# A change to a kernel

A Trainium2 kernel in raw Bass. Each change is traced through the code before it is run; then its result is given, and at the end why.

## The inputs

From the reference program:

~~~python
D_MODEL = 1024
BATCH = 1
SEQ = 512
DEPTH = 2
GRID_W = 64
CTX_LEN = 256
BRANCH_W = D_MODEL // 2
N_BRANCH = 3
M_HEADS = 4
M_DV = BRANCH_W // M_HEADS
M_DQK = M_DV // 2
M_CHUNK = 128
M_INIT = -1e30
POOL_GROUPS = 4
POOL_GC = BRANCH_W // POOL_GROUPS
POOL_WINDOWS = (2, 4, 8, 16)
NA_HEADS = 8
NA_DH = BRANCH_W // NA_HEADS
NA_KH = 8
NA_KW = 16
N_EXPERTS = 16
EXPERT_FF = D_MODEL
EC_FACTOR = 2
ROPE_BASE = 10000.0
RMS_EPS = 1e-6
N_MOD = 6
SPLIT_SIZES = (M_HEADS * M_DQK, M_HEADS * M_DQK, M_HEADS * M_DV, M_HEADS * M_DV, 4 * M_HEADS,
               POOL_GROUPS * POOL_GC, NA_HEADS * NA_DH, NA_HEADS * NA_DH, NA_HEADS * NA_DH,
               N_BRANCH * D_MODEL)
PROJ_W = sum(SPLIT_SIZES)
kernel_name = 'hybrid_mlstm_pool_natten_ecmoe_dit'
_drawn_inputs = setup_inputs
def setup_inputs(seed: int = 0) -> dict:
    key = jax.random.key(seed)
    ks = jax.random.split(key, 20)
    f32 = jnp.float32
    def nrm(k, shape, scale):
        return jax.random.normal(k, shape, f32) * scale
    D = D_MODEL
    lin = jnp.linspace(3.0, 6.0, M_HEADS, dtype=f32)
    gb_base = jnp.zeros((4, M_HEADS), f32).at[1].set(lin).at[3].set(lin)
    return {
        'x': nrm(ks[0], (BATCH, SEQ, D), 1.0),
        'c': nrm(ks[1], (BATCH, D), 1.0),
        'ctx': nrm(ks[2], (BATCH, CTX_LEN, D), 1.0),
        'c_ctx': nrm(ks[3], (D,), 1.0),
        'norm_gain': 1.0 + nrm(ks[4], (DEPTH, 4, D), 0.05),
        'ada_w': nrm(ks[5], (DEPTH, D, N_MOD * D), 0.5 * D ** -0.5),
        'ada_b': nrm(ks[6], (DEPTH, N_MOD * D), 0.02),
        'w_in': nrm(ks[7], (DEPTH, D, PROJ_W), D ** -0.5),
        'mlstm_gate_bias': gb_base[None] + nrm(ks[8], (DEPTH, 4, M_HEADS), 0.1),
        'pool_w': nrm(ks[9], (DEPTH, POOL_GROUPS, POOL_GC, POOL_GC), POOL_GC ** -0.5),
        'pool_scale': 1.0 + nrm(ks[10], (DEPTH, BRANCH_W), 0.1),
        'na_rpb': nrm(ks[11], (DEPTH, NA_HEADS, 2 * NA_KH - 1, 2 * NA_KW - 1), 0.1),
        'w_branch': nrm(ks[12], (DEPTH, N_BRANCH, BRANCH_W, D), BRANCH_W ** -0.5),
        'w_out': nrm(ks[13], (DEPTH, D, D), D ** -0.5),
        'router_w': nrm(ks[14], (DEPTH, D, N_EXPERTS), D ** -0.5),
        'w_gate': nrm(ks[15], (DEPTH, N_EXPERTS, D, EXPERT_FF), D ** -0.5),
        'w_up': nrm(ks[16], (DEPTH, N_EXPERTS, D, EXPERT_FF), D ** -0.5),
        'w_down': nrm(ks[17], (DEPTH, N_EXPERTS, EXPERT_FF, D), EXPERT_FF ** -0.5),
    }
def setup_inputs(seed=0):
    import zlib
    import numpy as np
    out = dict(_drawn_inputs(seed))
    spreads = {}
    factors = {'na_rpb': 3.789}
    for name, (base, spread) in spreads.items():
        noise = np.random.default_rng([zlib.crc32(name.encode()), seed]).standard_normal(out[name].shape)
        drawn = base * np.exp(spread * noise) if base else spread * noise
        out[name] = __import__('jax').numpy.asarray(drawn.astype(out[name].dtype))
    for name, factor in factors.items():
        out[name] = (out[name] * factor).astype(out[name].dtype)
    return out
~~~

## The kernel

This version passes the check below. Parts that the changes do not touch are left out, as marked.

~~~python
import concourse.bass as bass
from concourse import mybir
from contextlib import ExitStack
F32 = mybir.dt.float32
U32 = mybir.dt.uint32
ALU = mybir.AluOpType
ACT = mybir.ActivationFunctionType
AX = mybir.AxisListType
D, S, CTX, DEPTH = 1024, 512, 256, 2
TOK = S + CTX
P = 128
KD = D // P
LT, CT = S // P, CTX // P
NT = LT + CT
BW = D // 2
KB = BW // P
MH, DV, DK = 4, 128, 64
NH, DH = 8, 64
GW, ROWS = 64, 8
# ... lines 20 to 22 left out
NE, FF = 16, 1024
# ... lines 24 to 27 left out
RPW = 64
LCOL, CCOL = 8, 8 + S + 8
CI, CU, CL, CMF, CMB, CNM, CED, CCOS, CSIN = 0, 128, 256, 384, 512, 640, 768, 832, 1088
CW = 1344
def constants():
# ... lines 33 to 51 left out
    half = DK // 2
# ... lines 53 to 62 left out
def build(nc, A, out):
    ctx = ExitStack()
    with ctx:
        def sb(name, width, dt=F32, parts=P):
            return ctx.enter_context(nc.sbuf_tensor(name, [parts, width], dt))
        made = {}
        def sem(name):
            if name not in made:
                made[name] = ctx.enter_context(nc.semaphore(name))
            return made[name]
# ... lines 73 to 75 left out
        x_sb = sb("x_sb", NT * D)[:, :].rearrange("p (t d) -> p t d", t=NT)
        ring_lo = sb("ring_lo", 3 * SLOT)
        ZW = 29000
# ... lines 79 to 85 stand in the diff
            ap = area[0:parts, off:off + width]
            return ap.rearrange(pattern, **k) if pattern else ap
        ident = cst[:, CI:CI + P]
        tri_f, tri_b = cst[:, CU:CU + P], cst[:, CL:CL + P]
        mask_d = [cst[:, CMF:CMF + P], cst[:, CMB:CMB + P]]
        at = [0]
# ... lines 92 to 104 stand in the diff
        ss, rstd, = sm(NT), sm(NT)
        gw = sm(KD * 16, "p (k n) -> p k n", k=KD)
# ... lines 107 to 149 left out
        prT = [cut(zone, o + 512 * i, None, 512) for i in range(2)]; o += 1024
# ... lines 151 to 156 stand in the diff
        pB = cut(zone, o, "p (g t) -> p g t", 4 * PADW, g=4); o += 4 * PADW
# ... lines 158 to 169 left out
        affn = cut(zone, 24600, "p (t e) -> p t e", NT * NE, t=NT)
        affT = cut(zone, 24700, None, TOK, parts=NE)
# ... lines 172 to 190 stand in the diff
        v_dram = [dram(f"v_dram{l}", (S, BW)) for l in range(DEPTH)]
        xn_dram = [dram(f"xn_dram{l}", (TOK, D)) for l in range(DEPTH)]
        moe_dram = [dram(f"moe_dram{l}", (TOK, D)) for l in range(DEPTH)]
        units, filled = {}, [0] * 6
        def add(key, src, slot, pat, **k):
            filled[slot] += 1
            units[key] = (src, slot, filled[slot], pat, k)
        w_in, ada, wbr, wout = A["w_in"], A["ada_w"], A["w_branch"], A["w_out"]
        def kn512(w, c):
            return w[:, c:c + 512].rearrange("(k p) n -> p k n", p=P)
        moe_base = []
        for l in range(DEPTH):
            n = [0]
# ... lines 204 to 214 stand in the diff
                    nxt(("bg", b, j), kn512(w_in[l], C_BG + D * b + 512 * j))
# ... lines 216 to 219 left out
            for s in range(6):
                filled[s] += NE
# ... lines 222 to 230 stand in the diff
            return sem(f"w_ready{s}")
        released = {}
# ... lines 233 to 238 left out
        def TW(l):
            return P * nt(l)
        def streams(l):
# ... lines 242 to 247 stand in the diff
            us = [("L", hg, b, h4) for hg in range(2) for b in range(NB) for h4 in range(4)]
# ... lines 249 to 253 left out
        def _(pe):
            mm, tr = nc.tensor.matmul, nc.tensor.transpose
            def unit(key):
                src, slot, count, _, _ = units[key]
                pe.wait_ge(w_ready(slot), 16 * count)
# ... lines 259 to 264 stand in the diff
                ph = NPH * l
# ... lines 266 to 282 stand in the diff
                        if k == 0:
# ... lines 284 to 298 left out
                            pe.wait_ge(sem("proj_out"), l * PER["proj_out"] + g - 7)
# ... lines 300 to 302 left out
                        i.then_inc(sem("proj"), 1)
                    released[l, name] = ("proj", l * PER["proj"] + g)
                pe.wait_ge(sem("proj_out"), l * PER["proj_out"] + g - 7)
# ... lines 306 to 310 left out
                i.then_inc(sem("proj"), 1)
# ... lines 312 to 338 left out
                for st in range(6):
# ... lines 340 to 345 stand in the diff
                            a_rows(bank(0), r, c).then_inc(sem("m_arow"), 1)
# ... lines 347 to 352 left out
                                pe.wait_ge(sem("m_C"), l * PER["m_C"] + 2 * st + r - 1)
# ... lines 354 to 371 left out
                        if st < 5:
                            pe.wait_ge(sem("m_vw"), l * PER["m_vw"] + 2 * st + r + 1)
                            if 2 * st + r:
                                pe.wait_ge(sem("m_C"), l * PER["m_C"] + 2 * st + r)
                            for h in range(MH):
                                q0 = 64 * (h % 2)
# ... lines 378 to 383 stand in the diff
                    if t >= 2:
# ... lines 385 to 387 left out
                    i.then_inc(sem("oproj"), 1)
# ... lines 389 to 402 left out
                            pe.wait_ge(sem("np_out"), l * PER["np_out"] + g - 3)
# ... lines 404 to 408 left out
                        i.then_inc(sem("np"), 1)
# ... lines 410 to 412 left out
                    pe.wait_ge(sem("np_out"), l * PER["np_out"] + g - 3)
# ... lines 414 to 416 left out
                    i.then_inc(sem("np"), 1)
# ... lines 418 to 420 left out
                def scores(n):
# ... lines 422 to 426 left out
                    sp = bank(n % 2)
# ... lines 428 to 495 left out
                        pe.wait_ge(sem("mg_free"), l * PER["mg_free"] + bi * KD + (f + 1))
# ... lines 497 to 504 left out
                        i.then_inc(sem("mg_mm"), 1)
# ... lines 506 to 538 left out
                for t in range(nt(l)):
                    i = tr(PS[1][0:NE, t * P:(t + 1) * P], affn[:, t, :], ident)
# ... lines 541 to 548 stand in the diff
                    pe.sem_inc(sem("pe_turn"), 1)
                    for k in range(KD):
# ... lines 551 to 585 stand in the diff
        def _(act):
            A_ = nc.scalar.activation
            n_link = [0]
            def link(ins):
# ... lines 590 to 601 stand in the diff
                        link(A_(junk, src[:, t, :], ACT.Square, accum_out=ss[:, t:t + 1]))
                    act.drain()
                    A_(ss[:, 0:tiles], ss[:, 0:tiles], ACT.Sqrt, bias=epsc, scale=1.0 / D).then_inc(sem(f"{tag}_ss{l}"), 1)
                def norm_cols(tag, tiles, dst, which):
                    act.wait_ge(sem(f"{tag}_rstd{l}"), 1)
                    for t in range(0, tiles, 2):
                        A_(xn[:, t, :], x_sb[:, t, :], ACT.Copy, scale=rstd[:, t:t + 1]).then_inc(sem(f"{tag}_xn{l}"), 1)
                    for k in range(KD):
                        act.wait_ge(sem(f"{tag}_T{l}"), k + 1)
                        A_(dst[:, k, 0:S], PS[k % 4][:, 0:S], ACT.Identity, bias=cS[which][:, k, 0:1],
                           scale=cA[which][:, k, 0:1]).then_inc(sem(f"{tag}_colL{l}"), 1)
                if first:
                    act.wait_ge(sem("x_in"), 32)
# ... lines 615 to 620 left out
                        act.wait_ge(sem("proj"), l * PER["proj"] + g + 1)
                        if name == "qk":
                            A_(qk_tm[:, t, 0:256], bank(g % 8)[:, 0:256], ACT.Copy, scale=DK ** -0.5)
                            A_(qk_tm[:, t, 256:512], bank(g % 8)[:, 256:512], ACT.Copy).then_inc(sem("proj_out"), 1)
                        else:
                            A_(v_ext[:, t, :, 0:DV], bank(g % 8).rearrange("p (h n) -> p h n", h=MH), ACT.Copy)\
                                .then_inc(sem("proj_out"), 1)
# ... lines 628 to 642 left out
                for st in range(6):
                    for r in range(2):
                        c = (FW, BWD)[r][st]
                        if c < nt(l):
                            act.wait_ge(sem("m_dm"), l * PER["m_dm"] + u + 1)
                            A_(dmat, dmat, ACT.Exp).then_inc(sem("m_D"), 1)
# ... lines 649 to 654 stand in the diff
                    if t:
                        act.wait_ge(sem("hfin"), l * PER["hfin"] + t)
                    A_(osig, bank(t % 2), ACT.Sigmoid).then_inc(sem("osig"), 1)
                    act.wait_ge(sem("hss"), l * PER["hss"] + t + 1)
                    A_(hss, hss, ACT.Sqrt, bias=epsc, scale=1.0 / DV).then_inc(sem("hroot"), 1)
# ... lines 660 to 665 left out
                    act.wait_ge(sem("np"), l * PER["np"] + g + 1)
                    A_(knT[:, f, :], PS[g % 4][:, 0:TOK], ACT.Copy).then_inc(sem("np_out"), 1)
                    g += 1
                for f in range(KB):
                    act.wait_ge(sem("np"), l * PER["np"] + g + 1)
# ... lines 671 to 674 left out
                        .then_inc(sem("np_out"), 1)
                    g += 1
                for t in range(NT):
                    act.wait_ge(sem("np"), l * PER["np"] + g + 1)
# ... lines 679 to 681 left out
                        A_(vstage[t % 2], PS[g % 4][:, 0:512], ACT.Copy).then_inc(sem("np_out"), 1)
                    else:
                        A_(vctx[:, t - LT, :], PS[g % 4][:, 0:512], ACT.Copy).then_inc(sem("np_out"), 1)
# ... lines 685 to 717 left out
                        act.wait_ge(sem("mg_mm"), l * PER["mg_mm"] + bi * KD + (f + 1))
                        act.wait_ge(sem("mg_free"), l * PER["mg_free"] + bi * KD + (f + 1))
                        A_(sg[f % 2][:, 0:TW(l)], PS[(f % 2) * 2 + 1][:, 0:TW(l)], ACT.Sigmoid).then_inc(sem("mg_sg"), 1)
# ... lines 721 to 727 left out
                for t in range(nt(l)):
# ... lines 729 to 731 left out
                    A_(ss[:, t:t + 1], ss[:, t:t + 1], ACT.Sqrt, bias=epsc, scale=1.0 / D).then_inc(sem("yss"), 1)
# ... lines 733 to 736 left out
                A_(aexp[:, 0:nt(l)], aexp[:, 0:nt(l)], ACT.Exp).then_inc(sem("aexp"), 1)
                phase_end(act, ph + 12)
# ... lines 739 to 756 stand in the diff
                squares("n3", nt(l), xn)
        @block.vector
        def _(dve):
            V = nc.vector
            n_link = [0]
            def link(ins):
# ... lines 763 to 786 stand in the diff
                    dve.wait_ge(sem(f"{tag}_ss{l}"), 1)
                    link(V.reciprocal(rstd[:, 0:tiles], ss[:, 0:tiles]))
                    dve.sem_inc(sem(f"{tag}_rstd{l}"), 1)
# ... lines 790 to 801 left out
                    dve.wait_ge(sem("proj_out"), l * PER["proj_out"] + t + 1)
# ... lines 803 to 815 left out
                dve.wait_ge(sem("proj"), l * PER["proj"] + 13)
# ... lines 817 to 873 left out
                for st in range(6):
                    for r in range(2):
# ... lines 876 to 882 left out
                                .then_inc(sem("m_dm"), 1)
                            dve.wait_ge(sem("m_s"), l * PER["m_s"] + u + 1)
                            dve.wait_ge(sem("m_D"), l * PER["m_D"] + u + 1)
# ... lines 886 to 899 left out
                        if st < 5:
                            dve.wait_ge(sem("m_kv"), l * PER["m_kv"] + 2 * st + r + 1)
                            for q in range(2):
                                V.tensor_tensor(Cdec[64 * q:64 * q + 64], Cst[64 * q:64 * q + 64, r],
                                                xp2[64 * q:64 * q + 64, r, c, q::2].unsqueeze(2).to_broadcast([64, 2, 129]),
                                                ALU.mult)
# ... lines 906 to 911 stand in the diff
                        dve.wait_ge(sem("mtr"), l * PER["mtr"] + t)
                    hs = hsum[:, t, :].rearrange("p (h n) -> p h n", h=MH)
                    link(V.tensor_tensor(htmp, hsum[:, t, :], hsum[:, t, :], ALU.mult))
                    V.tensor_reduce(hss, htmp.rearrange("p (h n) -> p h n", h=MH), AX.X, ALU.add).then_inc(sem("hss"), 1)
# ... lines 916 to 923 left out
                ng = len(us) // 4
                def fin(grp):
                    kind, hg, b, _ = us[grp * 4]
                    dve.wait_ge(sem("a_otr"), l * PER["a_otr"] + grp + 1)
                    src = bank(6)[:, 0:256]
                    if kind == "L":
                        dst = brT[:, 2, 2 * hg:2 * hg + 2, 0:S].rearrange("p f (r b q) -> p f r b q", r=ROWS, b=NB)[:, :, :, b, ::-1]
                        src = src.rearrange("p (f r q) -> p f r q", f=2, r=ROWS)
                    else:
                        dst = brT[:, 2, 2 * hg:2 * hg + 2, S + b * P:S + (b + 1) * P]
                        src = src.rearrange("p (f q) -> p f q", f=2)
# ... lines 935 to 944 left out
                for n, (kind, hg, b, h4) in enumerate(us):
                    dve.wait_ge(sem("a_s"), l * PER["a_s"] + n + 1)
                    sp = bank(n % 2)
# ... lines 948 to 984 left out
                for gi, w in enumerate(WINDOWS):
                    src = (pA, pB)[gi % 2]
# ... lines 987 to 992 left out
                dve.drain().then_inc(sem("mg_free"), 2)
                with dve.Fori(0, 3) as bi:
                    for f in range(KD):
                        dve.wait_ge(sem("mg_sg"), l * PER["mg_sg"] + bi * KD + (f + 1))
                        dve.wait_ge(sem("mg_tfree"), l * PER["mg_tfree"] + bi * KD + (f + 1))
                        V.tensor_tensor(mtmp[f % 2][:, 0:TW(l)], sg[f % 2][:, 0:TW(l)], PS[(f % 2) * 2][:, 0:TW(l)],
                                        ALU.mult).then_inc(sem("mg_free"), 1)
# ... lines 1000 to 1016 left out
                dve.wait_ge(sem("aexp"), l * PER["aexp"] + 1)
# ... lines 1018 to 1023 left out
                for s, t0, cnt in streams(l):
                    rows = affT[:, t0:t0 + cnt]
                    for j in range(cnt // 64):
# ... lines 1027 to 1030 left out
                        if j < cnt // 64 - 1:
                            link(V.match_replace(rows, tv[:, o8:o8 + 8], rows, -1.0))
# ... lines 1033 to 1044 stand in the diff
                    ps = PS[0][:, :].rearrange("p (k c) -> p k c", k=KD)
# ... lines 1046 to 1052 left out
                    i.then_inc(sem("xeT"), 1)
                dve.drain().then_inc(sem("hid"), 1)
                dve.wait_ge(sem("xe_T"), l * PER["xe_T"] + 1)
# ... lines 1056 to 1075 stand in the diff
                link(V.reciprocal(rstd[:, 0:n_t], ss[:, 0:n_t]))
# ... lines 1077 to 1080 left out
                dve.sem_inc(sem(f"x_done{l}"), 1)
        @block.gpsimd
        def _(pool):
            G = nc.gpsimd
            pool.wait_ge(sem("const_in"), 16)
            for l in range(DEPTH):
                ph = NPH * l
                first = l == 0
# ... lines 1089 to 1096 left out
                            pool.wait_ge(sem("m_kv"), l * PER["m_kv"] + 2 * st + r)
                        G.tensor_tensor(vws, v_ext[:, c], xp1[:, r, c, :].unsqueeze(2).to_broadcast([P, MH, 129]), ALU.mult)\
                            .then_inc(sem("m_vw"), 1)
# ... lines 1100 to 1102 left out
                    pool.wait_ge(sem("np_out"), l * PER["np_out"] + 2 * KB + t + 1)
# ... lines 1104 to 1107 left out
                def load_tables(hg):
                    for r in range(ROWS):
                        src = A["rpb"]
                        src = bass.AP(src.tensor, src.offset + (l * NH + hg * 4) * 15 * RPW + (7 - r) * RPW,
# ... lines 1112 to 1144 left out
                pool.drain().then_inc(sem("mg_tfree"), 2)
                with pool.Fori(0, 3) as bi:
                    for f in range(KD):
                        pool.wait_ge(sem("mg_free"), l * PER["mg_free"] + bi * KD + (f + 3))
                        G.tensor_tensor(acc[:, f, 0:TW(l)], acc[:, f, 0:TW(l)], mtmp[f % 2][:, 0:TW(l)], ALU.add)\
                            .then_inc(sem("mg_tfree"), 1)
# ... lines 1151 to 1156 left out
                ns = nslot[l]
# ... lines 1158 to 1161 left out
                                         bass.IndirectOffsetOnAxis(ap=icur[0:ns, 0:1], axis=0)).then_inc(sem("xe_in"), 16)
                gather()
                pool.drain().then_inc(sem("ig_free"), 1)
                pool.wait_ge(sem("icur"), l * PER["icur"] + 1)
                gather()
                with pool.Fori(0, NE) as e:
                    pool.wait_ge(sem("icur"), l * PER["icur"] + e + 2)
                    pool.sem_inc(sem("pool_turn"), 1)
                    gather()
# ... lines 1171 to 1179 stand in the diff
                    .then_inc(sem("moe_in"), 16)
                phase_end(pool, ph + 13)
        @block.sync
        def _(sp):
            last = [None] * 6
            def load(key):
                src, slot, count, _, _ = units[key]
                if last[slot]:
                    sp.wait_ge(sem(last[slot][0]), last[slot][1])
# ... lines 1189 to 1197 stand in the diff
                        (48, 96, A["ada_b"][l].rearrange("(k p) -> k p", p=P)),
# ... lines 1199 to 1207 stand in the diff
                    .then_inc(sem("gw_in"), 16)
                for t in range(NT):
                    sp.dma_start(moe_dram[l][t * P:(t + 1) * P, :], A["zeros"]).then_inc(sem("zero_out"), 16)
# ... lines 1211 to 1222 stand in the diff
                        sp.wait_ge(sem(last[s][0]), last[s][1])
                    elif s == 3:
                        sp.wait_ge(sem("phase"), 4 * (NPH * l + 10))
                    expert_unit(0, s)
# ... lines 1227 to 1234 stand in the diff
            sp.wait_ge(sem(f"x_done{DEPTH - 1}"), 1)
            sp.dma_start(out[0].rearrange("(t p) d -> p t d", p=P), x_sb[:, 0:LT, :]).then_inc(sem("out"), 16)
            sp.wait_ge(sem("out"), 16)
# ... lines 1238 to 1256 left out
~~~

## The check

Each version is built for the chip and then run in the instruction-level simulator with its race detector on. The run must end, and the outputs must be finite and agree with the reference within bounds. A version can fail by a data race, a semaphore race, a deadlock, NaN or inf, wrong values, a read of memory that it has not written, or a refusal by the build. The simulator fills memory that was never written with NaN and refuses most reads of bytes that still belong to an earlier tile.

## Change 1, to the kernel above

~~~diff
--- before.py
+++ after.py
@@ -79,7 +79,7 @@
         zone = sb("zone", ZW)
         cst = sb("cst", CW)
         ones = sb("ones", P)
-        small = sb("small", 2600)
+        small = sb("small", 2960)
         def slot_ap(s):
             return ring_lo[:, s * SLOT:(s + 1) * SLOT] if s < 3 else zone[:, (s - 3) * SLOT:(s - 2) * SLOT]
         def cut(area, off, pattern=None, width=None, parts=P, **k):
@@ -92,13 +92,13 @@
         def sm(width, pattern=None, **k):
             o = at[0]
             at[0] += width
-            assert at[0] <= 2600
+            assert at[0] <= 2960
             return cut(small, o, pattern, width, **k)
         NP_ROWS = 100
         stage = [sm(P) for _ in range(DEPTH)]
         pcol = [sm(NP_ROWS) for _ in range(DEPTH)]
-        csil = sm(16)
-        modc = sm(96, "p (m s) -> p m s", m=48)
+        csil = sm(KD * 32, "p (k m) -> p k m", k=KD)
+        modc = [sm(96, "p (m s) -> p m s", m=48) for _ in range(DEPTH)]
         cA = [sm(16, "p (k s) -> p k s", k=KD) for _ in range(2)]
         cS = [sm(16, "p (k s) -> p k s", k=KD) for _ in range(2)]
         cG = [sm(16, "p (k s) -> p k s", k=KD) for _ in range(2)]
@@ -151,6 +151,7 @@
         o_tm = [cut(zone, o + 256 * i, None, 256) for i in range(2)]; o += 512
         vstage = [cut(zone, o + 512 * i, None, 512) for i in range(2)]; o += 1024
         assert o <= ZW, o
+        modr = cut(zone, 26900, "p (u n) -> p u n", 1536, u=12)
         o = Z0
         pu = cut(zone, o, "p (g t) -> p g t", 4 * PADW, g=4); o += 4 * PADW
         pA = cut(zone, o, "p (g t) -> p g t", 4 * PADW, g=4); o += 4 * PADW
@@ -172,19 +173,22 @@
         tv = cut(zone, 25500, None, 96, parts=NE)
         ti = cut(zone, 25600, None, 96, parts=NE).bitcast(U32)
         tif = cut(zone, 25700, None, 96, parts=NE)
-        gval = cut(zone, 25800, None, NE)
-        gidx = cut(zone, 25820, None, NE + 2).bitcast(U32)
-        icur = cut(zone, 25840, None, 1).bitcast(U32)
-        iprev = cut(zone, 25842, None, 1).bitcast(U32)
-        gcur = cut(zone, 25841, None, 1)
-        aexp = cut(zone, 25850, "p (t e) -> p t e", NT * NE, t=NT)
-        asum, arec = cut(zone, 25950, None, NT), cut(zone, 25960, None, NT)
+        gidx = cut(zone, 25800, None, NE + 2).bitcast(U32)
+        icur = cut(zone, 25820, None, 1).bitcast(U32)
+        twide = cut(zone, 26100, "p (x g n) -> p x g n", 512, parts=NE, x=2, g=2)
+        gval = cut(zone, 25822, "p (g e) -> p g e", 2 * NE, g=2)
+        sidx = cut(zone, 25854, "p (g e) -> p g e", 2 * NE, g=2).bitcast(U32)
+        gcur = cut(zone, 25886, None, 2)
+        iprev = cut(zone, 25888, None, 2).bitcast(U32)
+        aexp = cut(zone, 25900, "p (t e) -> p t e", NT * NE, t=NT)
+        asum, arec = cut(zone, 26000, None, NT), cut(zone, 26010, None, NT)
         xe = cut(zone, 18432, None, 1024)
         xeT = cut(zone, 19456, "p (k c) -> p k c", 768, k=KD)
-        gsil = cut(zone, 20224, None, 384)
-        hid = cut(zone, 20608, "p (f c) -> p f c", 768, f=KD)
-        yfm = cut(zone, 21376, "p (f c) -> p f c", 768, f=KD)
-        ytm = cut(zone, 22144, None, 1024)
+        gsil = cut(zone, 20224, None, 768)
+        hidm = cut(zone, 20992, None, 768)
+        hidL = cut(zone, 21760, "p (b g m) -> p b g m", 512, b=4, g=2)
+        hidC = cut(zone, 22272, "p (b g m) -> p b g m", 256, b=2, g=4)
+        ytm = cut(zone, 22528, None, 768)
         PS = [ctx.enter_context(nc.psum_tensor(f"ps{i}", [P, 1024], F32)) for i in range(4)]
         def bank(j):
             return PS[j // 2][:, (j % 2) * 512:(j % 2) * 512 + 512]
@@ -204,11 +208,15 @@
             def nxt(key, src):
                 add((l,) + key, src, n[0] % 3, None)
                 n[0] += 1
-            for j in range(12):
-                nxt(("ada", j), kn512(ada[l], 512 * j))
+            if l == 0:
+                for j in range(12):
+                    nxt(("ada", 0, j), kn512(ada[0], 512 * j))
             for name, c in (("qk", C_QK), ("v", C_V), ("o", C_O), ("kn", C_KN), ("qn", C_QN), ("vn", C_VN),
                             ("pu", C_PU)):
                 nxt((name,), kn512(w_in[l], c))
+                if name == "v" and l + 1 < DEPTH:
+                    for j in range(12):
+                        nxt(("ada", l + 1, j), kn512(ada[l + 1], 512 * j))
             for b in range(3):
                 nxt(("wb", b), wbr[l, b].rearrange("(k p) n -> p k n", p=P))
                 for j in range(2):
@@ -222,9 +230,9 @@
         PER = dict(hss=6, hroot=6, fabs=1, ga=1, gexp=1, gsum=1, lf=1, logit=1, aff=1, afftr=1, asub=1, aexp=1, top=1,
                    toptr=1, softp=1, moe_in=16, xn_out=16, m_C0=1, pu=1, pw_in=16, arow=12, amax=12,
                    qk_tr=6, qkT=6, m_arow=12, m_s=12, m_qc=12, m_sd=12, m_sdt=12, m_sdT=12, m_num=12, m_h=12,
-                   m_dm=12, m_D=12, m_kv=10, m_vw=10, m_C=10, ada_done=12, mg_mm=24, mg_sg=24, mg_free=26,
-                   mg_tfree=26, unit_done=96, gsil=32, hid=33, icur=17, iprev=16, ig_free=17, xe_T=17, xeT=17, y_T=16,
-                   yfm=32, ytm=17, xe_in=288, y_added=256, proj=13, proj_out=12, np=14, np_out=14, oproj=6,
+                   m_dm=12, m_D=12, m_kv=10, m_vw=10, m_C=10, mg_mm=24, mg_sg=24, mg_free=26,
+                   mg_tfree=26, unit_done=96, gsil=16, hid=17, hid_T=16, hidL=16, icur=17, iprev=16, ig_free=17, xe_T=17, xeT=17, y_T=16,
+                   yfm=32, ytm=17, xe_in=288, y_added=512, proj=13, proj_out=12, np=14, np_out=14, oproj=6,
                    osig=6, hfin=6, mT=6, mtr=6, tab_in=256, a_bm=32, a_s=48, a_exp=48, a_max=48, a_tr=48,
                    a_pT=48, a_pv=48, a_o=12, a_otr=12, a_fin=12, pup=4, pin=4, pmap=4, y=6, yss=6, y_free=8)
         def w_ready(s):
@@ -242,6 +250,7 @@
             return [(0, 0, S)] + ([(1, S, CTX)] if l == 0 else [])
         def both():
             return [(0, 0, S), (1, S, CTX)]
+        SETS = [[(0, 0, 64, 2, 0), (1, 64, 32, 4, 512)], [(0, 0, 64, 2, 0)]]
         nslot = [96, 64]
         FW, BWD = [4, 5, 0, 1, 2, 3], [5, 4, 3, 2, 1, 0]
         def att_units(l):
@@ -259,6 +268,21 @@
                 return slot_ap(slot)
             def k8(w):
                 return w.rearrange("p (k n) -> p k n", k=KD)
+            def ada_unit(l, la, j, b):
+                w = k8(unit((l, "ada", la, j)))
+                for k in range(KD):
+                    for q in range(4):
+                        i = mm(bank(b)[32 * q:32 * q + 32, (j % 4) * P:(j % 4 + 1) * P], csil[:, k, :],
+                               w[:, k, q * P:(q + 1) * P], start=(k == 0 and j % 4 == 0), stop=(k == KD - 1),
+                               skip_group_check=True)
+                i.then_inc(sem("ada_done"), 1)
+                released[l, "ada", la, j] = ("ada_done", 12 * la + j + 1)
+            def ada_columns(la, banks):
+                for j in range(12):
+                    if j % 4 == 0:
+                        pe.wait_ge(sem("ada_rows"), 3 * la + j // 4 + 1)
+                    i = tr(bank(banks[j // 4])[:, (j % 4) * P:(j % 4 + 1) * P], modr[:, j, :], ident)
+                i.then_inc(sem("ada_T"), 1)
             pe.wait_ge(sem("const_in"), 16)
             pe.wait_ge(sem("ones_set"), 1)
             for l in range(DEPTH):
@@ -266,17 +290,15 @@
                 first = l == 0
                 if l:
                     pe.wait_ge(sem(f"growS1_{l - 1}"), 1)
-                pe.wait_ge(sem("stage_in"), 80 * (l + 1))
-                tr(bank(0)[:, 0:NP_ROWS], stage[l][0:NP_ROWS, :], ident[0:NP_ROWS, 0:NP_ROWS]).then_inc(sem("stage_T"), 1)
-                pe.wait_ge(sem("csil"), 1)
-                for j in range(12):
-                    w = k8(unit((l, "ada", j)))
-                    for c in range(4):
-                        for k in range(KD):
-                            i = mm(bank(1)[:, (j * 4 + c) * 2:(j * 4 + c) * 2 + 2], w[:, k, c * P:(c + 1) * P],
-                                   csil[:, k::8], start=(k == 0), stop=(k == KD - 1))
-                    i.then_inc(sem("ada_done"), 1)
-                    released[l, "ada", j] = ("ada_done", l * PER["ada_done"] + j + 1)
+                else:
+                    pe.wait_ge(sem("stage_in"), 80 * DEPTH)
+                    for j in range(DEPTH):
+                        i = tr(bank(0)[:, j * P:j * P + NP_ROWS], stage[j][0:NP_ROWS, :], ident[0:NP_ROWS, 0:NP_ROWS])
+                    i.then_inc(sem("stage_T"), 1)
+                    pe.wait_ge(sem("csil"), 1)
+                    for j in range(12):
+                        ada_unit(0, 0, j, 1 + j // 4)
+                    ada_columns(0, (4, 5, 6))
                 phase_end(pe, ph + 1)
                 def to_columns(tag, tiles):
                     for k in range(KD):
@@ -340,6 +362,11 @@
                     for r in range(2):
                         c = (FW, BWD)[r][st]
                         outp = c < nt(l)
+                        if first:
+                            j = 2 * st + r
+                            if j == 8:
+                                pe.wait_ge(sem("ada_rows"), 4)
+                            ada_unit(0, 1, j, (1, 7, 1)[j // 4])
                         if outp:
                             if u:
                                 pe.wait_ge(sem("m_h"), l * PER["m_h"] + u)
@@ -378,6 +405,8 @@
                                 i = mm(PS[3][q0:q0 + 64, (h // 2) * 129:(h // 2) * 129 + 129],
                                        qk_tm[:, c, 256 + h * 64:256 + h * 64 + 64], vws[:, h, :], start=True, stop=True)
                             i.then_inc(sem("m_kv"), 1)
+                if first:
+                    ada_columns(1, (1, 7, 0))
                 phase_end(pe, ph + 5)
                 w = k8(unit((l, "o")))
                 for t in range(nt(l)):
@@ -541,8 +570,12 @@
                 i.then_inc(sem("afftr"), 1)
                 ns = nslot[l]
                 pe.wait_ge(sem("top"), l * PER["top"] + 1)
-                tr(bank(1)[0:ns, 0:NE], tv[:, 0:ns], ident[0:NE, 0:NE])
-                tr(bank(1)[0:ns, 16:16 + NE], tif[:, 0:ns], ident[0:NE, 0:NE]).then_inc(sem("toptr"), 1)
+                tr(bank(1)[0:ns, 0:NE], tif[:, 0:ns], ident[0:NE, 0:NE])
+                for x in range(2):
+                    for g in range(len(SETS[l])):
+                        c = 16 + (2 * x + g) * NE
+                        i = tr(bank(1)[:, c:c + NE], twide[:, x, g, :], ident[0:NE, 0:NE])
+                i.then_inc(sem("toptr"), 1)
                 phase_end(pe, ph + 12)
                 def gather_T(e, add_):
                     pe.wait_ge(sem("xe_in"), l * PER["xe_in"] + 16 * e + 16 * (1 + add_))
@@ -551,35 +584,38 @@
                         i = tr(PS[0][:, k * 128:k * 128 + ns], xe[0:ns, k * P:(k + 1) * P], ident[0:ns, 0:ns])
                     i.then_inc(sem("xe_T"), 1)
                 gather_T(0, 0)
+                def products(src, s, lhs, banks):
+                    w = slot_ap(s).rearrange("p (k n) -> p k n", k=4)
+                    hk = s % 2
+                    for gi, (_, c0, M, G, _) in enumerate(SETS[l]):
+                        W = D // G
+                        for k in range(4 * hk, 4 * hk + 4):
+                            for j in range(G):
+                                i = mm(bank(banks[gi])[j * M:(j + 1) * M, 0:W], lhs(gi, k), w[:, k % 4, j * W:(j + 1) * W],
+                                       start=(k == 0), stop=(k == KD - 1))
+                    i.then_inc(sem("unit_done"), 1)
                 with pe.Fori(0, NE) as e:
                     pe.wait_ge(sem("xeT"), l * PER["xeT"] + e + 1)
-                    for half in range(2):
-                        for j in range(2):
-                            s = 2 * half + j
-                            pe.wait_ge(w_ready(s), e * 16 + 16 * (moe_base[l][s] + 1))
-                            w = k8(slot_ap(s))
-                            for f in range(4):
-                                for k in range(KD):
-                                    i = mm(bank(2 + s)[:, f * ns:(f + 1) * ns], w[:, k, f * P:(f + 1) * P],
-                                           xeT[:, k, 0:ns], start=(k == 0), stop=(k == KD - 1))
-                            i.then_inc(sem("unit_done"), 1)
+                    for s in range(4):
+                        pe.wait_ge(w_ready(s), e * 16 + 16 * (moe_base[l][s] + 1))
+                        products(e, s, lambda gi, k: xeT[:, k, SETS[l][gi][1]:SETS[l][gi][1] + SETS[l][gi][2]],
+                                 ((2, 4), (3, 5))[s // 2])
                     gather_T(e, 1)
-                    pe.wait_ge(sem("hid"), l * PER["hid"] + 2 * e + 3)
-                    for half in range(2):
-                        s = 4 + half
+                    pe.wait_ge(sem("ytm"), l * PER["ytm"] + e + 1)
+                    pe.wait_ge(sem("hid"), l * PER["hid"] + e + 2)
+                    for b in range(4):
+                        i = tr(bank(6)[:, b * P:(b + 1) * P], hidm[:, b * P:(b + 1) * P], ident)
+                    if first:
+                        for b in range(2):
+                            i = tr(bank(7)[:, b * P:(b + 1) * P], hidm[:, 512 + b * P:512 + (b + 1) * P], ident)
+                    i.then_inc(sem("hid_T"), 1)
+                    pe.wait_ge(sem("hidL"), l * PER["hidL"] + e + 1)
+                    if first:
+                        pe.wait_ge(sem("hidC"), e + 1)
+                    for s in range(4, 6):
                         pe.wait_ge(w_ready(s), e * 16 + 16 * (moe_base[l][s] + 1))
-                        w = k8(slot_ap(s))
-                        for f in range(4):
-                            for k in range(KD):
-                                i = mm(bank(2 + half)[:, f * ns:(f + 1) * ns], w[:, k, f * P:(f + 1) * P],
-                                       hid[:, k, 0:ns], start=(k == 0), stop=(k == KD - 1))
-                        i.then_inc(sem("unit_done"), 1)
-                    pe.wait_ge(sem("yfm"), l * PER["yfm"] + 2 * e + 2)
-                    pe.wait_ge(sem("ytm"), l * PER["ytm"] + e + 1)
-                    pe.sem_inc(sem("pe_turn"), 1)
-                    for k in range(KD):
-                        i = tr(PS[3][0:ns, k * P:(k + 1) * P], yfm[:, k, 0:ns], ident)
-                    i.then_inc(sem("y_T"), 1)
+                        products(e, s, lambda gi, k: hidL[:, k % 4, k // 4, :] if gi == 0 else hidC[:, k % 2, k // 2, :],
+                                 (3, 5))
                 phase_end(pe, ph + 13)
                 gain_rows(1)
         @block.scalar
@@ -590,12 +626,19 @@
                 n_link[0] += 1
                 ins.then_inc(sem("act_link"), 1)
                 act.wait_ge(sem("act_link"), n_link[0])
+            def ada_rows(la, j, b):
+                act.wait_ge(sem("ada_done"), 12 * la + 4 * j + 4)
+                A_(modr[:, 4 * j:4 * j + 4, :], bank(b).rearrange("p (u n) -> p u n", u=4), ACT.Copy)\
+                    .then_inc(sem("ada_rows"), 1)
             for l in range(DEPTH):
                 ph = NPH * l
                 first = l == 0
                 if first:
                     act.wait_ge(sem("pcol"), 1)
-                    A_(csil[:, :], pcol[0][:, 0:16], ACT.Silu).then_inc(sem("csil"), 1)
+                    A_(csil[:, :, 0:2], pcol[0][:, 0:16].rearrange("p (s k) -> p k s", s=2), ACT.Silu)\
+                        .then_inc(sem("csil"), 1)
+                    for j in range(3):
+                        ada_rows(0, j, 1 + j)
                 phase_end(act, ph + 1)
                 def squares(tag, tiles, src):
                     for t in range(tiles):
@@ -649,6 +692,9 @@
                             act.wait_ge(sem("m_sdt"), l * PER["m_sdt"] + u + 1)
                             A_(sdT, bank(0), ACT.Copy).then_inc(sem("m_sdT"), 1)
                             u += 1
+                        if first and (2 * st + r) % 4 == 3:
+                            j = (2 * st + r) // 4
+                            ada_rows(1, j, (1, 7, 1)[j])
                 phase_end(act, ph + 5)
                 for t in range(nt(l)):
                     act.wait_ge(sem("oproj"), l * PER["oproj"] + t + 1)
@@ -739,18 +785,21 @@
                 ns = nslot[l]
                 act.drain().then_inc(sem("ytm"), 1)
                 with act.Fori(0, NE) as e:
-                    for half in range(2):
-                        act.wait_ge(sem("unit_done"), l * PER["unit_done"] + 6 * e + (2 * half + 1))
-                        act.wait_ge(sem("hid"), l * PER["hid"] + 2 * e + (half + 1))
-                        A_(gsil[:, 0:4 * ns], bank(2 + 2 * half)[:, 0:4 * ns], ACT.Silu).then_inc(sem("gsil"), 1)
-                    for half in range(2):
-                        act.wait_ge(sem("unit_done"), l * PER["unit_done"] + 6 * e + (5 + half))
-                        A_(yfm[:, 4 * half:4 * half + 4, 0:ns],
-                           bank(2 + half)[:, 0:4 * ns].rearrange("p (f c) -> p f c", f=4), ACT.Copy)\
-                            .then_inc(sem("yfm"), 1)
-                    act.wait_ge(sem("y_T"), l * PER["y_T"] + e + 1)
+                    act.wait_ge(sem("unit_done"), l * PER["unit_done"] + 6 * e + 2)
+                    act.wait_ge(sem("hid"), l * PER["hid"] + e + 1)
+                    i = A_(gsil[:, 0:512], bank(2), ACT.Silu)
+                    if first:
+                        i = A_(gsil[:, 512:768], bank(4)[:, 0:256], ACT.Silu)
+                    i.then_inc(sem("gsil"), 1)
+                    act.wait_ge(sem("hid_T"), l * PER["hid_T"] + e + 1)
+                    A_(hidL.rearrange("p b g m -> p (b g m)"), bank(6), ACT.Copy).then_inc(sem("hidL"), 1)
+                    act.wait_ge(sem("iprev"), l * PER["iprev"] + e + 1)
                     act.wait_ge(sem("ig_free"), l * PER["ig_free"] + e + 1)
-                    A_(ytm[0:ns, :], PS[3][0:ns, :], ACT.Copy, scale=gcur[0:ns, :]).then_inc(sem("ytm"), 1)
+                    act.wait_ge(sem("unit_done"), l * PER["unit_done"] + 6 * e + 6)
+                    i = A_(ytm[:, 0:512], bank(3), ACT.Copy, scale=gcur[:, 0:1])
+                    if first:
+                        i = A_(ytm[:, 512:768], bank(5)[:, 0:256], ACT.Copy, scale=gcur[:, 1:2])
+                    i.then_inc(sem("ytm"), 1)
                 phase_end(act, ph + 13)
                 put_rows(1)
                 act.wait_ge(sem("moe_in"), l * PER["moe_in"] + 16)
@@ -763,24 +812,33 @@
                 n_link[0] += 1
                 ins.then_inc(sem("dve_link"), 1)
                 dve.wait_ge(sem("dve_link"), n_link[0])
+            def ada_cols(la, banks):
+                dve.wait_ge(sem("ada_T"), la + 1)
+                for j, b in enumerate(banks):
+                    src = bank(b).rearrange("p (u q m) -> p u q m", u=4, q=4)[:, :, :, 0:2]
+                    i = V.tensor_tensor(modc[la][:, 16 * j:16 * j + 16, :].rearrange("p (u q) s -> p u q s", u=4), src,
+                                        pcol[la][:, 48 + 16 * j:64 + 16 * j].rearrange("p (u q) -> p u q", u=4)
+                                        .unsqueeze(3).to_broadcast([P, 4, 4, 2]), ALU.add)
+                link(i)
+            link(V.memset(csil, 0.0))
             V.memset(epsc, EPS)
             V.memset(ones[:, :], 1.0).then_inc(sem("ones_set"), 1)
             dve.wait_ge(sem("const_in"), 16)
             for l in range(DEPTH):
                 ph = NPH * l
                 first = l == 0
-                dve.wait_ge(sem("stage_T"), l + 1)
-                link(V.tensor_copy(pcol[l], bank(0)[:, 0:NP_ROWS]))
-                dve.sem_inc(sem("pcol"), 1)
-                dve.wait_ge(sem("ada_done"), l * PER["ada_done"] + 12)
-                link(V.tensor_tensor(modc, bank(1)[:, 0:96].rearrange("p (m s) -> p m s", s=2),
-                                     pcol[l][:, 48:96].unsqueeze(2).to_broadcast([P, 48, 2]), ALU.add))
+                if first:
+                    dve.wait_ge(sem("stage_T"), 1)
+                    for j in range(DEPTH):
+                        link(V.tensor_copy(pcol[j], bank(0)[:, j * P:j * P + NP_ROWS]))
+                    dve.sem_inc(sem("pcol"), 1)
+                    ada_cols(0, (4, 5, 6))
                 for i, (sh, sc, gt, g_in, g_out) in enumerate(((0, 1, 2, 0, 1), (3, 4, 5, 2, 3))):
                     gcol = pcol[l][:, 16:48].rearrange("p (g k) -> p g k", g=4)
-                    V.tensor_copy(cS[i], modc[:, sh * 8:sh * 8 + 8, :])
-                    link(V.tensor_scalar(cA[i], modc[:, sc * 8:sc * 8 + 8, :], 1.0, None, ALU.add))
+                    V.tensor_copy(cS[i], modc[l][:, sh * 8:sh * 8 + 8, :])
+                    link(V.tensor_scalar(cA[i], modc[l][:, sc * 8:sc * 8 + 8, :], 1.0, None, ALU.add))
                     link(V.tensor_tensor(cA[i], cA[i], gcol[:, g_in, :].unsqueeze(2).to_broadcast([P, 8, 2]), ALU.mult))
-                    V.tensor_tensor(cG[i], modc[:, gt * 8:gt * 8 + 8, :],
+                    V.tensor_tensor(cG[i], modc[l][:, gt * 8:gt * 8 + 8, :],
                                     gcol[:, g_out, :].unsqueeze(2).to_broadcast([P, 8, 2]), ALU.mult)
                 phase_end(dve, ph + 1)
                 def norm_cols(tag, tiles, dst, which):
@@ -906,6 +964,8 @@
                             dve.drain()
                             V.tensor_tensor(Cst[:, r], Cdec, PS[3][:, 0:258].rearrange("p (g n) -> p g n", g=2), ALU.add)\
                                 .then_inc(sem("m_C"), 1)
+                if first:
+                    ada_cols(1, (1, 7, 0))
                 phase_end(dve, ph + 5)
                 for t in range(nt(l)):
                     if t:
@@ -1033,12 +1093,21 @@
                 link(V.tensor_copy(tif[:, 0:nslot[l]], ti[:, 0:nslot[l]]))
                 if first:
                     link(V.tensor_scalar(tif[:, 64:96], tif[:, 64:96], float(S), None, ALU.add))
+                for g, (s, c0, M, G, _) in enumerate(SETS[l]):
+                    wv = twide.rearrange("p x g (j m) -> p x g j m", m=M)
+                    V.tensor_copy(wv[:, 0, g], tv[:, c0:c0 + M].unsqueeze(1).to_broadcast([NE, G, M]))
+                    for j in range(G):
+                        i = V.tensor_scalar(wv[:, 1, g, j], tif[:, c0:c0 + M], float(G), float(j), ALU.mult, ALU.add)
+                link(i)
                 dve.sem_inc(sem("top"), 1)
                 dve.wait_ge(sem("toptr"), l * PER["toptr"] + 1)
                 ns = nslot[l]
-                V.tensor_copy(gval[0:ns, 0:NE], bank(1)[0:ns, 0:NE])
-                V.tensor_copy(gidx[0:ns, 0:NE], bank(1)[0:ns, 16:16 + NE])
-                link(V.tensor_copy(gidx[0:ns, NE:NE + 2], bank(1)[0:ns, 16:18]))
+                V.tensor_copy(gidx[0:ns, 0:NE], bank(1)[0:ns, 0:NE])
+                V.tensor_copy(gidx[0:ns, NE:NE + 2], bank(1)[0:ns, 0:2])
+                for g in range(len(SETS[l])):
+                    V.tensor_copy(gval[:, g, :], bank(1)[:, 16 + g * NE:16 + (g + 1) * NE])
+                    i = V.tensor_copy(sidx[:, g, :], bank(1)[:, 48 + g * NE:48 + (g + 1) * NE])
+                link(i)
                 link(V.tensor_copy(icur[0:ns, :], gidx[0:ns, 0:1]))
                 phase_end(dve, ph + 12)
                 def modulate(tag_e):
@@ -1056,20 +1125,23 @@
                 V.tensor_copy(icur[0:ns, :], gidx[0:ns, 1:2]).then_inc(sem("icur"), 1)
                 modulate(0)
                 with dve.Fori(0, NE) as e:
-                    V.tensor_copy(gcur[0:ns, :], gval[0:ns, bass.ds(e, 1)])
                     dve.wait_ge(sem("ig_free"), l * PER["ig_free"] + e + 1)
-                    V.tensor_copy(iprev[0:ns, :], gidx[0:ns, bass.ds(e, 1)]).then_inc(sem("iprev"), 1)
-                    for half in range(2):
-                        dve.wait_ge(sem("unit_done"), l * PER["unit_done"] + 6 * e + (2 * half + 2))
-                        dve.wait_ge(sem("gsil"), l * PER["gsil"] + 2 * e + (half + 1))
-                        V.tensor_tensor(hid[:, 4 * half:4 * half + 4, 0:ns],
-                                        gsil[:, 0:4 * ns].rearrange("p (f c) -> p f c", f=4),
-                                        bank(3 + 2 * half)[:, 0:4 * ns].rearrange("p (f c) -> p f c", f=4), ALU.mult)\
-                            .then_inc(sem("hid"), 1)
+                    ng = len(SETS[l])
+                    V.tensor_copy(gcur[:, 0:ng], gval[:, 0:ng, bass.ds(e, 1)].rearrange("p g o -> p (g o)"))
+                    V.tensor_copy(iprev[:, 0:ng], sidx[:, 0:ng, bass.ds(e, 1)].rearrange("p g o -> p (g o)"))\
+                        .then_inc(sem("iprev"), 1)
+                    dve.wait_ge(sem("unit_done"), l * PER["unit_done"] + 6 * e + 4)
+                    dve.wait_ge(sem("gsil"), l * PER["gsil"] + e + 1)
+                    i = V.tensor_tensor(hidm[:, 0:512], gsil[:, 0:512], bank(3), ALU.mult)
+                    if first:
+                        i = V.tensor_tensor(hidm[:, 512:768], gsil[:, 512:768], bank(5)[:, 0:256], ALU.mult)
+                    i.then_inc(sem("hid"), 1)
+                    if first:
+                        dve.wait_ge(sem("hid_T"), e + 1)
+                        V.tensor_copy(hidC.rearrange("p b g m -> p (b g m)"), bank(7)[:, 0:256]).then_inc(sem("hidC"), 1)
                     dve.wait_ge(sem("xe_T"), l * PER["xe_T"] + e + 2)
                     V.tensor_copy(icur[0:ns, :], gidx[0:ns, bass.ds(e + 2, 1)]).then_inc(sem("icur"), 1)
                     modulate(e)
-                    dve.wait_ge(sem("ytm"), l * PER["ytm"] + e + 2)
                 phase_end(dve, ph + 13)
                 dve.wait_ge(sem(f"growS1_{l}"), 1)
                 dve.wait_ge(sem(f"n3_ss{l}"), 1)
@@ -1171,9 +1243,13 @@
                     pool.wait_ge(sem("iprev"), l * PER["iprev"] + e + 1)
                     pool.wait_ge(sem("ytm"), l * PER["ytm"] + e + 2)
                     pool.sem_inc(sem("pool_turn"), 1)
-                    G.indirect_dma_start(moe_dram[l][0:TW(l), :], bass.IndirectOffsetOnAxis(ap=iprev[0:ns, 0:1], axis=0),
-                                         ytm[0:ns, :], None, compute_op=ALU.add).then_inc(sem("y_added"), 16)
-                    pool.wait_ge(sem("y_added"), l * PER["y_added"] + 16 * e + 16)
+                    nset = len(SETS[l])
+                    for g, (_, _, M, parts, c) in enumerate(SETS[l]):
+                        W = D // parts
+                        G.indirect_dma_start(moe_dram[l][0:TW(l), :].rearrange("t (j n) -> (t j) n", n=W),
+                                             bass.IndirectOffsetOnAxis(ap=iprev[:, g:g + 1], axis=0),
+                                             ytm[:, c:c + W], None, compute_op=ALU.add).then_inc(sem("y_added"), 16)
+                    pool.wait_ge(sem("y_added"), l * PER["y_added"] + 16 * nset * e + 16 * nset)
                     pool.sem_inc(sem("ig_free"), 1)
                 pool.wait_ge(sem("xe_in"), (l + 1) * PER["xe_in"])
                 pool.dma_start(xn[:, 0:nt(l), :], moe_dram[l][0:TW(l), :].rearrange("(t p) d -> p t d", p=P))\
@@ -1189,9 +1265,8 @@
                 nk = src.shape[1]
                 sp.dma_start(slot_ap(slot).rearrange("p (k n) -> p k n", k=nk), src).then_inc(w_ready(slot), 16)
                 last[slot] = released[key]
+            sp.dma_start(cst[:, :], A["tables"]).then_inc(sem("const_in"), 16)
             for l in range(DEPTH):
-                if l == 0:
-                    sp.dma_start(cst[:, :], A["tables"]).then_inc(sem("const_in"), 16)
                 rows = ((0, 8, A["c"][0].rearrange("(k p) -> k p", p=P)),
                         (8, 16, A["c_ctx"].rearrange("(k p) -> k p", p=P)),
                         (16, 48, A["norm_gain"][l].rearrange("g (k p) -> (g k) p", p=P)),
@@ -1199,9 +1274,9 @@
                         (96, 100, A["pool_scale"][l].rearrange("(k p) -> k p", p=P)))
                 for r0, r1, src in rows:
                     sp.dma_start(stage[l][r0:r1, :], src).then_inc(sem("stage_in"), 16)
-                if l == 0:
-                    sp.dma_start(x_sb[:, 0:LT, :], A["x"][0].rearrange("(t p) d -> p t d", p=P)).then_inc(sem("x_in"), 16)
-                    sp.dma_start(x_sb[:, LT:NT, :], A["ctx"][0].rearrange("(t p) d -> p t d", p=P)).then_inc(sem("x_in"), 16)
+            sp.dma_start(x_sb[:, 0:LT, :], A["x"][0].rearrange("(t p) d -> p t d", p=P)).then_inc(sem("x_in"), 16)
+            sp.dma_start(x_sb[:, LT:NT, :], A["ctx"][0].rearrange("(t p) d -> p t d", p=P)).then_inc(sem("x_in"), 16)
+            for l in range(DEPTH):
                 sp.dma_start(gw, w_in[l][:, C_G:C_G + 16].rearrange("(k p) n -> p k n", p=P)).then_inc(sem("gw_in"), 16)
                 sp.dma_start(rw, A["router_w"][l].rearrange("(k p) n -> p k n", p=P)).then_inc(sem("gw_in"), 16)
                 sp.dma_start(gbias, A["mlstm_gate_bias"][l].rearrange("(o g) h -> o (g h)", o=1).to_broadcast([P, 16]))\
@@ -1211,12 +1286,12 @@
                 for key in units:
                     if key[0] == l:
                         load(key)
-                exp_src = [(A["w_gate"], 0), (A["w_up"], 0), (A["w_gate"], 512), (A["w_up"], 512),
+                exp_src = [(A["w_gate"], 0), (A["w_gate"], 512), (A["w_up"], 0), (A["w_up"], 512),
                            (A["w_down"], 0), (A["w_down"], 512)]
                 def expert_unit(e, s):
                     w, c = exp_src[s]
-                    sp.dma_start(slot_ap(s).rearrange("p (k n) -> p k n", k=KD),
-                                 w[l][bass.ds(e, 1), :, c:c + 512].rearrange("o (k p) n -> p (o k) n", p=P))\
+                    sp.dma_start(slot_ap(s).rearrange("p (k n) -> p k n", k=4),
+                                 w[l][bass.ds(e, 1), c:c + 512, :].rearrange("o (k p) n -> p (o k) n", p=P))\
                         .then_inc(w_ready(s), 16)
                 for s in range(6):
                     if s < 3:
@@ -1227,8 +1302,10 @@
                 with sp.Fori(1, NE) as e:
                     for s in range(6):
                         sp.wait_ge(sem("unit_done"), l * PER["unit_done"] + 6 * e + (s - 5))
+                        sp.sem_inc(sem("sp_turn"), 1)
                         s2, back = (s - 2) % 6, 1 if s < 2 else 0
                         sp.wait_ge(w_ready(s2), 16 * e + 16 * (moe_base[l][s2] + 1 - back))
+                        sp.sem_inc(sem("sp_turn"), 1)
                         expert_unit(e, s)
                 for s in range(6):
                     last[s] = ("unit_done", l * PER["unit_done"] + 6 * NE - 5 + s)
~~~

### Trace

1. Hunks in order.
- `small` grows from 2600 to 2960 words. `csil` becomes [P, 8, 32], and `modc` becomes one tile per layer.
- `modr` is new: zone 26900, 12 × 128 words.
- The zone is re-cut: `twide`, `gval`, `sidx`, `gcur`, `iprev`, `hidm`, `hidL`, `hidC`, `ytm`.
- The units: layer 1's twelve ada loads now follow layer 0's "v" load. `PER` changes and `SETS` is new.
- PE gains `ada_unit` and `ada_columns`. Layer 0 uses banks 1, 2, 3 and then 4, 5, 6. Layer 1 runs inside the mLSTM loop on banks 1, 7, 1, and its columns go to banks 1, 7, 0.
- PE gains the `twide` transposes and new expert products: gate in banks 2 and 4, up in 3 and 5, down in 3 and 5, hid transposes in 6 and 7.
- Act gains `ada_rows` and a new expert loop. DVE gains `ada_cols` and a new expert loop, and loses its end-of-iteration `ytm` wait. Pool issues two scatter-adds per expert. SP reorders its loads.

2. Space. The additions are 256 − 16 = 240 words for `csil` and 96 for the second `modc`, 336 in all. The allowance grew by 360, so a total that met 2600 meets 2960. `modr` ends at 26900 + 1536 = 28436, below 29000. Whether mLSTM tiles lie over 26900 is on lines left out.

3. Zone pieces. `gidx` is 25800–25818, `icur` 25820, `gval` 25822–25854, `sidx` to 25886, `gcur` to 25888, `iprev` to 25890, `aexp` 25900–25996. `twide` is 26100–26612. `gsil` ends at 20992, `hidm` at 21760, `hidL` at 22272, `hidC` at 22528, `ytm` at 23296. These are disjoint.

4. Does `ada_unit` accumulate properly? The output is `bank(b)[32 * q:32 * q + 32, ...]`, 32 rows at starts 0, 32, 64, 96. The start flag is set at k = 0, j % 4 = 0, once per q. The Trainium skill's PSUM page says the flag clears the bits of the whole bank on the written quadrant, so blocks j % 4 = 1, 2, 3 find clear bits and overwrite, then add for k ≥ 1. Columns 2 to 31 of `csil` come from `link(V.memset(csil, 0.0))`, which precedes the `pcol` increment that Act waits on. The sums are sound.

5. Layer 0 columns. Act reads banks 1, 2, 3 while the transposes write 4, 5, 6, behind `ada_rows` ≥ 1, 2, 3. No bank is shared. DVE waits `ada_T` ≥ 1.

6. Layer 1 rows. For st = 0, r = 0, j = 0 goes to bank 1. Units 0–3 fill bank 1, 4–7 fill bank 7, 8–11 fill bank 1 again. Before j = 8, PE has `pe.wait_ge(sem("ada_rows"), 4)`. Layer 0 gave 3, so 4 means that Act's first layer 1 read of bank 1 is complete. That reuse is closed.

7. Layer 1 columns, last trip. At st = 5, r = 1, PE issues unit 11 to bank 1 and `ada_done` reaches 24. It continues with that step's mLSTM work, then calls `ada_columns(1, (1, 7, 0))`. There j = 0 waits `3 * la + j // 4 + 1` = 4, and the transpose writes bank 1, columns 0–127. The value 4 was reached several steps before.

8. Who still reads bank 1? Act at st = 5, r = 1 does `A_(sdT, bank(0), ACT.Copy).then_inc(sem("m_sdT"), 1)`. Then, with (2·5 + 1) % 4 = 3, it calls `ada_rows(1, 2, 1)`. That waits `ada_done` ≥ 12 + 8 + 4 = 24 and copies all 512 columns of bank 1 into `modr[:, 8:12]`. Its completion raises `ada_rows` to 6.

9. Could something else order this read before PE's j = 0 write? The last Act increment in the step before the copy is `m_sdT`, which comes earlier than the copy. After the copy Act has only `phase_end(act, ph + 5)`, and PE's matching `phase_end` follows `ada_columns`. DVE reaches `ada_cols(1, ...)` only after `ada_T`. Some PE lines of the step are left out, but no semaphore other than `ada_rows` = 6 or the later phase can carry the end of that copy. The wait for 6 stands at j = 8, after bank 1's four blocks and bank 7's four are already issued.

10. Consequence: PE may write bank 1 while Act reads it, in the same bank and all quadrants. The Trainium skill's PSUM page calls this a collision between two engines. It is also a plain overwrite of rows not yet copied.

11. Bank 7 at j = 4 waits `ada_rows` ≥ 5, the end of its own reader, and bank 0 at j = 8 is behind 6. Only bank 1 is open there.

12. Top-k layout. L index is row·2 + j with W = 512, C index is (row + 512)·4 + j with W = 256. Both match the `(t j) n` view. L rows stay below token 512 and C rows above, so one expert's two adds touch disjoint rows. `y_added` waits 16·nset·(e + 1), and 16·2·16 = 512 agrees with `PER`.

13. Hidden layout. L: partition g·64 + m, block b holds hidden units g·512 + b·128, so k = 4g + b, which is `k % 4, k // 4`. C: k = 2g + b, which is `k % 2, k // 2`. Both agree with the loads of rows (k p).

14. Expert bank reuse. Act's `ytm` copy of expert e reads banks 3 and 5 after `unit_done` 6e + 6. In trip e + 1, PE writes bank 3 at s = 2 after only `xeT` ≥ e + 2 and `w_ready`; its `ytm` wait comes after the four products. Does `xeT` imply the copy? `modulate(e)` follows `xe_T` e + 2, raised by `gather_T(e, 1)` before the down products, and DVE's old `ytm` wait is removed. SP's weights depend on `unit_done` alone. So nothing orders that read before the write either, a second open pair in PSUM.

15. Weighing. The arithmetic and layouts hold. Two pairs of accesses are unordered: bank 1 at the end of layer 0's mLSTM phase, met first, and banks 3 and 5 between experts. In the first, the copy and the transposes both become ready just after the last `m_sdT`, so they are close in time as well. The forecast is that the race detector reports a data race on PSUM bank 1 between Act's `ada_rows(1, 2, 1)` and PE's `ada_columns(1, ...)`.

Verdict before the run: it fails with a data race (chance of passing: 5 in 100).

### Result

The version failed with a data race.

~~~text
PsumBankConflict: PSUM bank conflict (core 0): PE WRITE(ps0) and the earlier Activation READ(ps0) both use PSUM bank 1, partitions 0-31, and nothing orders them: the earlier instruction is Activation instruction #85 and engine PE is only synchronized with Activation instructions through #84.
Prior Instruction I-5233 : ACT Activation wait:S[ada_done]>=24 out=[dt.float32@zone_set+27924:[[29000, 128], [1, 512]]] in=[dt.float32@ps0_set+512:[[1024, 128], [1, 512]], 0, 1, 0] func=ActivationFunctionType.Copy  update:S[ada_rows]++1
Current Instruction I-1521 :  PE Matmult wait:S[ada_rows]>=4 out=[dt.float32@ps0_set+512:[[1024, 128], [1, 128]]] in=[dt.float32@cst_set:[[1344, 128], [1, 128]], dt.float32@zone_set+26900:[[29000, 128], [1, 128]]] start_tensor_calc=True stop_tensor_calc=True is_transpose=True tile_size=(128, 128) tile_position=(0, 0) 
~~~

## Trying a fix

Steps 7 to 10 found it: Activation #85 is the bank 1 copy behind `ada_done` ≥ 24, and the PE transpose waits only for `ada_rows` ≥ 4, not 6. Step 14's banks 3 and 5 need a `ytm` wait ahead of the up products.

~~~diff
--- before.py
+++ after.py
@@ -279,7 +279,6 @@
                 released[l, "ada", la, j] = ("ada_done", 12 * la + j + 1)
             def ada_columns(la, banks):
+                pe.wait_ge(sem("ada_rows"), 3 * la + 3)
                 for j in range(12):
-                    if j % 4 == 0:
-                        pe.wait_ge(sem("ada_rows"), 3 * la + j // 4 + 1)
                     i = tr(bank(banks[j // 4])[:, (j % 4) * P:(j % 4 + 1) * P], modr[:, j, :], ident)
                 i.then_inc(sem("ada_T"), 1)
@@ -599,8 +598,9 @@
                     for s in range(4):
                         pe.wait_ge(w_ready(s), e * 16 + 16 * (moe_base[l][s] + 1))
+                        if s == 2:
+                            pe.wait_ge(sem("ytm"), l * PER["ytm"] + e + 1)
                         products(e, s, lambda gi, k: xeT[:, k, SETS[l][gi][1]:SETS[l][gi][1] + SETS[l][gi][2]],
                                  ((2, 4), (3, 5))[s // 2])
                     gather_T(e, 1)
-                    pe.wait_ge(sem("ytm"), l * PER["ytm"] + e + 1)
                     pe.wait_ge(sem("hid"), l * PER["hid"] + e + 2)
                     for b in range(4):
~~~

Waiting for 6 puts every row copy before the first column transpose, and Act can reach 6 without the transposes. The moved `ytm` wait covers the previous expert's copies from banks 3 and 5; those need nothing from the waiting products, so no cycle appears. No count changes. The risk left is a hidden fault in the expert loop, such as the two scatter-adds in flight together, or in left-out lines; a pass is more likely than not. Chance of passing: 66 in 100.

The patched version passed the check.

The run confirms that the patched version passes, both layers' waits included; it was not run on a chip. The patch cures the `ada_rows` fault with a real order. For layer 1, 6 is exactly what the first transpose needs. For layer 0 it orders more than needed, giving up the overlap of the first transposes with the later row copies. The move of the `ytm` wait follows from printed lines, but no run tested that hunk alone.

## Why change 1 failed

The rule that decides is that two engines' accesses to one PSUM bank and quadrant need an order; it comes from the Trainium skill's PSUM page and the message. Before the change no such pair stood here: each layer's ada products went to bank 1, PE transposed nothing back into it, and one DVE read behind the full `ada_done` count emptied it. In the changed version layer 0 is safe because it reads banks 1, 2, 3 and writes 4, 5, 6.

A chip is exposed too: the page gives `PSUM_COLLISION` and wrong data for accesses that overlap in time, and nothing in the failing version prevents the overlap.

The trace in hindsight. Steps 7 to 10 decided it, and they hold: they found the pair, the bank and the threshold.

Step 1 is false in "Pool issues two scatter-adds per expert": `SETS[1]` has one entry, so layer 1 issues one; two holds for layer 0.

Step 9's claim that no other semaphore carries the order rested partly on left-out PE lines; the message settles it. Step 15's remark that the two are close in time is a guess.

Step 14 is false in "SP's weights depend on `unit_done` alone": SP also waits for `w_ready(s2)` before each load, which orders nothing after Act's copy. Its second fault holds in the printed lines, though part of `modulate` is left out: trip e + 1 needs `ytm` ≥ e + 2 (above the layer's base) before s = 2, and the wait came after the products. The patched version does not have it, but no run shows it failing. Step 2's question about what lies over `modr` rests on left-out lines.

To carry over. When a PSUM bank is read in several rounds and then reused as an output, check that the first write is ordered after the last round's reader, by a wait or by another path, and not only after the copy that made the data being consumed. When a wait on an evacuating copy is moved or removed, check each matmul that rewrites that bank in the next trip.
